# A change to a kernel

A Trainium2 kernel in raw Bass. Each change is traced through the code before it is run; then its result is given, and at the end why.

## The inputs

From the reference program:

~~~python
D_MODEL = 1024
BATCH = 1
SEQ = 128
DEPTH = 2
DEC_BATCH = 1
DEC_SEQ = 256
PAST_LEN = 128
GRID_W = 64
N_EVEN = (DEPTH + 1) // 2
N_ODD = DEPTH // 2
EPS = 1e-6
GN_EPS = 64e-5
ROPE_BASE = 10000.0
Q_BLOCK = 128
H_A = 4
DK_A = 64
DV_A = 128
ALPHA_RANK = 16
GATE_NORM = 16.0
CHUNK = 64
H_B = 8
N_B = 64
W_LORA = 64
A_LORA = 64
G_LORA = 128
H_C = 8
Q_RANK = 256
KV_RANK = 128
NOPE_C = 64
ROPE_C = 32
DV_C = 64
H_D = 4
DH_D = 64
DV_D = 128
N_EXPERTS = 16
N_GROUPS = 4
EXPERTS_PER_GROUP = N_EXPERTS // N_GROUPS
TOP_K = 2
D_FF_EXPERT = 512
MIX_WIDTH = H_A * DV_A + H_B * N_B
EVEN_SPLITS = (H_A * DK_A, H_A * DK_A, H_A * DV_A, H_A * DV_A, 2 * ALPHA_RANK,
               H_B * N_B, H_B * N_B, H_B * N_B, 2 * W_LORA, 2 * A_LORA, G_LORA)
ODD_SPLITS = (Q_RANK, KV_RANK, ROPE_C, H_D * 2 * DH_D, H_D * 2 * DH_D, H_D * DV_D)
EVEN_COLS = sum(EVEN_SPLITS)
ODD_COLS = sum(ODD_SPLITS)
kernel_name = 'hybrid_diffusion_prefix_trunk_step'
~~~

The reference program's inputs, by name, type and shape:

~~~text
x_prompt: float32 [1, 128, 1024]
x_sample: float32 [1, 256, 1024]
state_gla: float32 [1, 1, 2, 4, 64, 128]
state_rwkv: float32 [1, 1, 2, 8, 64, 64]
cache_mla_ckv: float32 [1, 1, 128, 128]
cache_mla_krope: float32 [1, 1, 128, 32]
cache_diff_k: float32 [1, 1, 4, 2, 128, 64]
cache_diff_v: float32 [1, 1, 4, 128, 128]
c: float32 [1, 1024]
c_ctx: float32 [1024]
norm_g: float32 [2, 2, 1024]
w_mod: float32 [2, 1024, 6144]
b_mod: float32 [2, 6144]
ev_w_in: float32 [1, 1024, 3488]
gla_a_up: float32 [1, 2, 16, 256]
gla_a_b: float32 [1, 2, 256]
gla_o_g: float32 [1, 128]
rw_w0: float32 [1, 2, 512]
rw_w2: float32 [1, 2, 64, 512]
rw_a0: float32 [1, 2, 512]
rw_a2: float32 [1, 2, 64, 512]
rw_g2: float32 [1, 128, 512]
rw_kk: float32 [1, 512]
rw_ka: float32 [1, 512]
rw_rk: float32 [1, 8, 64]
rw_gn_g: float32 [1, 512]
rw_gn_b: float32 [1, 512]
ev_w_out: float32 [1, 1024, 1024]
od_w_in: float32 [1, 1024, 1952]
mla_qa_g: float32 [1, 256]
mla_q_up: float32 [1, 256, 768]
mla_kva_g: float32 [1, 128]
mla_kv_up: float32 [1, 128, 1024]
mla_qn_g: float32 [1, 96]
mla_kn_g: float32 [1, 96]
diff_qn_g: float32 [1, 64]
diff_kn_g: float32 [1, 64]
diff_lam: float32 [1, 4, 64]
diff_subln_g: float32 [1, 128]
od_w_out: float32 [1, 1024, 1024]
moe_w_router: float32 [1024, 16]
moe_b_router: float32 [16]
moe_w_gate: float32 [2, 16, 1024, 512]
moe_w_up: float32 [2, 16, 1024, 512]
moe_w_down: float32 [2, 16, 512, 1024]
~~~

## The kernel

This version passes the check below. Parts that the changes do not touch are left out, as marked.

~~~python
import math
from contextlib import ExitStack
import concourse.bass as bass
from concourse import mybir
F32 = mybir.dt.float32
I32 = mybir.dt.int32
ALU = mybir.AluOpType
ACT = mybir.ActivationFunctionType
AX = mybir.AxisListType
P = 128
D = 1024
KD = D // P
TILES = 3
NTOK = TILES * P
# ... lines 15 to 17 left out
NE = 16
FF = 512
KF = FF // P
SLOTS = 3
# ... lines 22 to 42 left out
NX = (2 * NTOK - NE) // P
ROWS = (NE + NX) * P
# ... lines 45 to 62 left out
def bc(ap, axis, n):
    a = ap.unsqueeze(axis)
    shape = list(a.shape)
    shape[axis] = n
    return a.broadcast_to(shape)
def build(nc, io, known):
    seen = {}
    count = {"pe": 0, "act": 0, "dve": 0, "pool": 0}
    with ExitStack() as ctx:
# ... lines 72 to 74 left out
        def sem(name):
            if name not in sems:
                sems[name] = ctx.enter_context(nc.semaphore(name))
            return sems[name]
        for e in count:
            sem(e)
        def tick(engine, *name):
            count[engine] += 1
            if name:
                seen[name] = (engine, count[engine])
            return sem(engine), 1
        def when(*name):
            engine, value = known.get(name, ("pe", 1)) if known is not None else ("pe", 1)
            if known and name not in known:
                raise KeyError(name)
            return sem(engine), value
        def end(engine, stage):
            seen[("end", engine, stage)] = (engine, count[engine])
# ... lines 93 to 98 left out
        PB = ctx.enter_context(nc.psum_tensor("PB", [P, 8, 512], F32))
        cst = sb("cst", NCONST)
        cols = sb("cols", NCOL)
        x = sb("x", TILES * D)
        hT = sb("hT", KD * NTOK)
        ring = sb("ring", SLOTS * CHUNK)
        gate = sb("gate", 2 * 2 * D)
        modT = sb("modT", 2 * 96)
        mulA = sb("mulA", 4 * KD * 2)
        scT = sb("scT", 16)
        small = sb("small", 256)
        brout = sb("brout", 16)
        wrout = sb("wrout", KD * NE)
# ... lines 112 to 114 left out
        Xd = nc.dram_tensor("dispatched", (ROWS, D), F32, kind="Internal").ap()
        Yd = nc.dram_tensor("expert_out", (ROWS, D), F32, kind="Internal").ap()
        arena_words = 26704
        arena = sb("arena", arena_words)
        def C(name, lo=0, n=None):
            s, w = _C[name]
            return cst[:, s + lo:s + (w if n is None else lo + n)]
        xv = x[:, :].rearrange("p (t d) -> p t d", t=TILES)
        hTv = hT[:, :].rearrange("p (k n) -> p k n", k=KD)
# ... lines 124 to 129 stand in the diff
        def carve(at):
            pos = [at]
# ... lines 132 to 140 left out
        oG = take(2 * 512).rearrange("p (t n) -> p t n", t=2)
# ... lines 142 to 158 left out
        aup = take(512)
        w2 = take(512)
# ... lines 161 to 167 stand in the diff
        xn = tokm.rearrange("p (b c) n -> p b (c n)", b=2)
        take = carve(0)
# ... lines 170 to 191 left out
        xb = take(2 * D).rearrange("p (b d) -> p b d", b=2)
        xT = take(2 * D).rearrange("p (b n) -> p b n", b=2)
# ... lines 194 to 196 left out
        yb = take(2 * D).rearrange("p (b d) -> p b d", b=2)
# ... lines 198 to 200 left out
        yg = slots_x[:, 0:6 * D].rearrange("p (c d) -> p c d", c=6)
        assert 2 * D + 2 * FF == TILES * D
        htok = arena[:, 3 * CHUNK + 2 * D:3 * CHUNK + 2 * D + TILES * D].rearrange("p (t d) -> p t d", t=TILES)
# ... lines 204 to 206 left out
            a, w = _M[name]
            return cmoe[:, a:a + w]
# ... lines 209 to 220 stand in the diff
        stream += [("mix", MIX_OOUT + n, ("outp", 1, n)) for n in range(2)]
        where, landed = {}, {}
        cnt = [0] * SLOTS
        for i, (kind, src, name) in enumerate(stream):
            s = (i if i < first else i - first) % SLOTS
            cnt[s] += 1
            where[name], landed[name] = s, 16 * cnt[s]
        w_land = [sem(f"w_landed{s}") for s in range(SLOTS)]
# ... lines 229 to 240 left out
        half = NE // 2
        per = [sum(1 for n in stream[:first] if where[n[2]] == m) for m in range(SLOTS)]
        per1 = [sum(1 for n in stream[first:] if where[n[2]] == m) for m in range(SLOTS)]
        for n in stream[first:]:
            landed[n[2]] += 16 * half
# ... lines 246 to 250 left out
        for l in range(2):
            ring_base = [16 * (per[m] + l * (half + per1[m])) for m in range(SLOTS)]
            base_loop.append(loop(blk, l * NE, 2, [w_land, w_land1], [ring_base, [16 * half * l] * 3],
                                  (x_land, 16 * half * l), (y_st, 16 * half * l + 16)))
            ext = [sem(f"ext{l}_w_landed{m}") for m in range(3)]
# ... lines 256 to 261 stand in the diff
            owner = [None] * SLOTS
            def load(kind, src, name):
                s = where[name]
# ... lines 265 to 267 left out
                dram = io["w_mod"][src[0], src[1]] if kind == "mod" else io["w_mix"][src]
                sp.dma_start(ring[:, s * CHUNK:(s + 1) * CHUNK], dram).then_inc(w_land[s], 16)
# ... lines 270 to 274 left out
            def experts(l):
# ... lines 276 to 289 left out
                n_extra = nc.sync.value_load(xtab[0:1, 7:8], min_val=0, max_val=NX)
                with sp.If(n_extra > 0):
                    X = extra_loop[l]
                    sp.wait_ge(*steps_of(L, "gu", None, NE - 1))
                    sp.wait_ge(*steps_of(L, "dn", None, NE - 1))
                    with sp.Fori(0, NX) as i:
                        e = nc.sync.value_load(xtab[0:1, bass.ds(i, 1)], min_val=0, max_val=NE - 1)
                        weights(X, l, i, 0, 0, e)
                        sp.wait_ge(*steps_of(X, "xT_p", i, -1))
                        sp.dma_start(xb[:, 0, :], Xd[bass.ds(i * P + NE * P, P), :]).then_inc(X["rows"][0][0], 16)
                sp.wait_ge(*when("y_all", l))
            for item in stream[:first]:
                load(*item)
            experts(0)
            for item in stream[first:]:
# ... lines 305 to 307 left out
        def _(pool):
# ... lines 309 to 323 left out
            def late_rows(g):
                meet(pool, "pool", f"units{g}")
                dma(rowsG, io["rows_gain"].partition_broadcast(P), "ld_late")
# ... lines 327 to 335 stand in the diff
                        if v > 1:
                            pool.wait_ge(*when("t1", *w, v - 1))
# ... lines 338 to 348 stand in the diff
                for h in range(4):
                    r = 64 * (h % 2)
# ... lines 351 to 370 left out
            def experts(l):
                meet(pool, "pool", f"mixer{l}")
                dma(cmoe, io["consts_moe"], "ld_cmoe")
                pool.wait_ge(sem("xd_zero"), 32)
                pool.wait_ge(*when("rows", l))
                for t in range(TILES):
                    pool.wait_ge(*when("htok", l, t))
                    for ch in range(2):
                        pool.indirect_dma_start(
                            Xd, bass.IndirectOffsetOnAxis(ap=rows_i[:, 3 * ch + t:3 * ch + t + 1], axis=0),
# ... lines 381 to 383 left out
                with pool.Fori(0, half) as i:
                    for b in range(2):
                        pool.wait_ge(*steps_of(L, "xT_p", i, b - 2))
                        pool.dma_start(xb[:, b, :], Xd[bass.ds(i * 2 * P + b * P, P), :]).then_inc(x_land[b], 16)
                pool.wait_ge(*when("y_all", l))
                for t in range(TILES):
                    for ch in range(2):
                        pool.indirect_dma_start(
                            yg[:, 3 * ch + t, :], None, Yd,
# ... lines 393 to 420 left out
        def _(pe):
            reader = [None] * 8
            def claim(b, *name):
                if reader[b] is not None:
                    pe.wait_ge(*when(*reader[b]))
                reader[b] = name
            def mm(out, lhsT, rhs, start=True, stop=True, **k):
                return nc.tensor.matmul(out, lhsT, rhs, start=start, stop=stop, **k)
            def tp(out, in_, n=P):
                return nc.tensor.transpose(out, in_, ident[0:n, 0:n])
            def chunk_landed(*name):
                pe.wait_ge(w_land[where[name]], landed[name])
                return slot[where[name]]
            def mod_chunk(l, n, bank):
                w = chunk_landed("modp", l, n)
                claim(bank, "modT", l, n)
                for j in range(4):
                    for k in range(KD):
# ... lines 439 to 448 stand in the diff
                    claim(4 + n % 2, "gate", l, n)
                    mm(PB[:, 4 + n % 2, :], C("ones"), xn[:, 0, 512 * (n % 2):512 * (n % 2) + 512])\
# ... lines 451 to 460 left out
            def project(name, tiles, chunks, width):
                bank = 0
                for n in range(chunks):
                    w = chunk_landed(*name, n)
                    ncol = min(512, width - 512 * n)
                    for i, t in enumerate(tiles):
                        claim(bank % 4, *name, "evac", n, i)
                        for k in range(KD):
                            ins = mm(PB[:, bank % 4, 0:ncol], hTv[:, k, t * P:(t + 1) * P], w[:, k, 0:ncol],
                                     k == 0, k == KD - 1)
                        bank += 1
                        ins.then_inc(*tick("pe", *name, "p", n, i))
                    seen[(*name, n)] = ("pe", count["pe"])
# ... lines 474 to 479 left out
            def gla(g, w, combo):
                u = (g, w)
                for i, d in combo:
                    pe.wait_ge(*when("loT", g, i))
                claim(0, "ga_z", *u)
                for i, d in combo:
                    ins = mm(PB[:, 0, 256 * d:256 * d + 256], loT[0:32, i, 3, :], aup[0:32, 256 * d:256 * d + 256])
# ... lines 487 to 491 left out
                for i, d in combo:
                    inc, rest = (C("le"), C("gt")) if d == 0 else (C("ge"), C("lt"))
                    la = tmpE[0][:, 256 * d:256 * d + 256]
                    mm(PB[:, 1, 256 * d:256 * d + 256], inc, la)
                    mm(PB[:, 2, 256 * d:256 * d + 256], rest, la)
                    for j in range(2):
                        ins = mm(PB[:, 3, 4 * d + 2 * j:4 * d + 2 * j + 2], la[:, 128 * j:128 * j + 128], C("half"))
# ... lines 499 to 508 left out
                for d in range(2):
                    pe.wait_ge(*when("gqkT", *u, d))
                    for h in range(4):
                        r, j = 64 * (h % 2), h // 2
                        ins = mm(PB[:, 6 + h % 2, 256 * d + 128 * j:256 * d + 128 * j + 128],
# ... lines 514 to 516 left out
                for i, d in combo:
                    claim(d, "gout", *u, d)
                    for h in range(4):
                        mm(PB[:, d, 128 * h:128 * h + 128], G4[:, h, 128 * d:128 * d + 128],
                           E[:, i, EV + 128 * h:EV + 128 * h + 128], h == 0, False, skip_group_check=True)
                for n in range(2):
                    for i, d in combo:
# ... lines 524 to 526 left out
                        for j in range(2):
                            mm(PB[r:r + CH, d, 256 * j:256 * j + 256], TT[d][:, j, r:r + CH], SG[:, d, j, :],
                               False, n == 1, skip_group_check=True)
                        claim(2 + d, "gS", *u, d, n)
                        for j in range(2):
                            ins = mm(PB[:, 2 + d, 256 * j:256 * j + 256],
# ... lines 533 to 535 left out
            def rwkv(g, i, d):
                u = (g, i, d)
                inc, exc = (C("le"), C("lt")) if d == 0 else (C("ge"), C("gt"))
                r = 64 * d
                claim(d, "r_zw", *u)
                mm(PB[:, d, :], loT[r:r + 64, i, 0, :], w2[r:r + 64, :]).then_inc(*tick("pe", "zw", *u))
                claim(2 + d, "r_za", *u)
                mm(PB[:, 2 + d, :], loT[r:r + 64, i, 1, :], a2[r:r + 64, :]).then_inc(*tick("pe", "zr", *u))
# ... lines 544 to 546 left out
                mm(PB[:, 4, :], inc, lw)
                claim(5, "e_exc", *u)
                mm(PB[:, 5, :], exc, lw)
                claim(6, "e_wc", *u)
                for j in range(4):
                    ins = mm(PB[:, 6, 2 * j:2 * j + 2], lw[:, 128 * j:128 * j + 128], C("half"))
                ins.then_inc(*tick("pe", "rcum", *u))
# ... lines 554 to 559 stand in the diff
                    claim(p, "TT", *u, p)
                    f = (2 * hf + p) * 128
                    for a in range(4):
                        ins = tp(PB[:, p, 128 * a:128 * a + 128], tokm[:, a, f:f + 128])
                    ins.then_inc(*tick("pe", "tT", *u, p))
                for p in range(2):
                    pe.wait_ge(*when("TT", *u, p))
                    T = TT[p]
                    for b in range(2):
                        r = 64 * b
                        claim(2 + 2 * p + b, "G", *u, p)
                        for a in range(2):
                            ins = mm(PB[:, 2 + 2 * p + b, 256 * a:256 * a + 256], T[r:r + 64, 2 + a, :], T[r:r + 64, 0:2, :])
                    ins.then_inc(*tick("pe", "gram", *u, p))
                    for b in range(2):
                        r, bank = 64 * b, (6 if p == 0 else 0) + b
# ... lines 576 to 582 stand in the diff
                            pe.wait_ge(*when("XT0", *u, p))
                        else:
                            pe.wait_ge(*when("X", *u, p, v - 1))
                        pe.wait_ge(*when("LJ", *u, p, v))
                        claim(6 + p, "T1", *u, p, v)
                        for b in range(2):
                            h = 2 * p + b
                            ins = mm(PB[:, 6 + p, 128 * b:128 * b + 128], LJ4[:, h, :], X4[:, h, :])
                        ins.then_inc(*tick("pe", "t1", *u, p, v))
                    for p in range(2):
# ... lines 593 to 595 left out
                        if v < 5:
                            claim(6 + p, "X", *u, p, v)
                            for b in range(2):
                                h = 2 * p + b
                                ins = mm(PB[:, 6 + p, 256 + 128 * b:384 + 128 * b], XT4[:, h, :], T14[:, h, :])
                            ins.then_inc(*tick("pe", "dx", *u, p, v))
                        claim(p, "XT", *u, p, v)
                        for b in range(2):
# ... lines 604 to 611 stand in the diff
                        if n:
                            pe.wait_ge(*when("S", *u, p, 0))
                        claim(2 + p, "RH", *u, p, n)
                        for b in range(2):
                            h = 2 * p + b
                            V = E[:, i, EVB + (4 * hf + h) * 64:EVB + (4 * hf + h + 1) * 64]
                            mm(PB[r:r + CH, 2 + p, 64 * b:64 * b + 64], G4[:, h, 256 + r:256 + r + CH], V, b == 0, False,
                               skip_group_check=True)
                        mm(PB[r:r + CH, 2 + p, 0:128], TT[p][:, 0, r:r + CH], SR[:, d, 2 * hf + p, :], False, True,
                           skip_group_check=True).then_inc(*tick("pe", "rh", *u, p, n))
                    claim(4, "Y", *u, n)
                    for h in range(4):
                        V = E[:, i, EVB + (4 * hf + h) * 64:EVB + (4 * hf + h + 1) * 64]
                        mm(PB[r:r + CH, 4, 64 * h:64 * h + 64], G4[:, h, 384 + r:384 + r + CH], V, h == 0, False,
                           skip_group_check=True)
                    for p in range(2):
                        mm(PB[r:r + CH, 4, 128 * p:128 * p + 128], TT[p][:, 1, r:r + CH], SR[:, d, 2 * hf + p, :],
                           False, False, skip_group_check=True)
                    for p in range(2):
# ... lines 631 to 634 left out
                        for b in range(2):
                            h = 2 * p + b
                            ins = mm(PB[r:r + CH, p, 64 * b:64 * b + 64], XT4[:, h, r:r + CH], RH[:, 64 * h:64 * h + 64],
                                     skip_group_check=True)
                        ins.then_inc(*tick("pe", "uu", *u, p, n))
                    for p in range(2):
                        pe.wait_ge(*when("U", *u, p, n))
                        claim(6 + p, "S", *u, p, n)
                        f = (2 * hf + p) * 128
                        mm(PB[:, 6 + p, 0:128], tokm[r:r + CH, 2, f:f + 128], UU[r:r + CH, 128 * p:128 * p + 128],
                           True, False, skip_group_check=True)
                        mm(PB[:, 6 + p, 0:128], tokm[r:r + CH, 3, f:f + 128], E[r:r + CH, i, EVB + f:EVB + f + 128],
                           False, True, skip_group_check=True).then_inc(*tick("pe", "su", *u, p, n))
                    for h in range(4):
                        ins = mm(PB[r:r + CH, 4, 64 * h:64 * h + 64], G4[:, h, 128 + r:128 + r + CH],
# ... lines 650 to 658 left out
            def even_out(g, i, t):
                pe.wait_ge(sem("ld_late"), 32 * (g + 1))
                claim(5, "omix", g, i)
                mm(PB[:, 5, :], loT[:, i, 2, :], g2w).then_inc(*tick("pe", "gm", g, i))
                mixed_T(("omix", g, i), lambda k: (oG if k < 4 else yR)[:, i, 128 * (k % 4):128 * (k % 4) + 128], t, 0)
# ... lines 664 to 670 left out
            def router(l):
# ... lines 672 to 676 left out
                for t in range(TILES):
                    for k in range(KD):
                        ins = mm(PB[:, 0, 16 * t:16 * t + 16], hTv[:, k, t * P:(t + 1) * P],
                                 wrout[:, 16 * k:16 * k + 16], k == 0, k == KD - 1)
# ... lines 681 to 691 left out
                for t in range(TILES + 1):
                    for q in range(t):
                        ins = mm(PB[:, 1, 16 * t:16 * t + 16], M("ones"), mask[:, 16 * q:16 * q + 16], q == 0,
                                 t == TILES and q == t - 1)
                    if t < TILES:
                        mm(PB[:, 1, 16 * t:16 * t + 16], M("earlier"), mask[:, 16 * t:16 * t + 16], t == 0, True)
# ... lines 698 to 734 left out
            def experts(l):
# ... lines 736 to 755 left out
                with pe.If(n_extra > 0):
                    X = extra_loop[l]
                    for step in ("hT_v", "y_a", "y_v"):
                        pe.wait_ge(*steps_of(L, step, None, NE - 1))
# ... lines 760 to 765 left out
            def odd_keys_queries():
# ... lines 767 to 785 left out
                for kt in range(4):
                    pe.wait_ge(*when("cqT", [0, 3, 1, 2][kt]))
                    for b in range(2):
                        claim(2 + b, "k_raw", kt)
                        ins = mm(PB[:, 2 + b, :], ckT[:, kt, :], kvup[:, 512 * b:512 * b + 512])
# ... lines 791 to 810 left out
            def attend():
# ... lines 812 to 825 left out
                def scores(u):
                    q, kk, vs, n = operands(u)
                    claim(u % 2, "prob", u)
                    mm(PB[:, u % 2, 0:128 * n], q, kk).then_inc(*tick("pe", "sc", u))
# ... lines 830 to 836 left out
                def values(u):
# ... lines 838 to 841 left out
                    for k, v in enumerate(vs):
                        ins = mm(PB[:, 4 + u % 2, 0:w], probT[:, u % 2, k, :], v, k == 0, k == len(vs) - 1)
# ... lines 844 to 858 left out
            pe.wait_ge(*when("scT"))
            for n in range(EARLY_MODS):
                mod_chunk(0, n, n % 2)
            norm(0, 0)
            for g, tiles in enumerate(((0,), (1, 2))):
# ... lines 864 to 877 left out
                    lora_T(g, i)
                for w, combo in enumerate(COMBOS[g]):
# ... lines 880 to 887 stand in the diff
                for i, t in enumerate(tiles):
                    even_out(g, i, t)
                end("pe", f"out_g{g}")
            for l in range(2):
# ... lines 892 to 904 left out
                project(("outp", l), (0, 1, 2), 2, D)
# ... lines 906 to 911 left out
        def _(act):
            def step(ins, *name):
                ins.then_inc(*tick("act", *name))
                act.wait_ge(sem("act"), count["act"])
# ... lines 916 to 942 left out
            def gla(g, w):
# ... lines 944 to 948 left out
                fn(t1, t1, ACT.Ln, "ln", *u, bias=1.0)
# ... lines 950 to 957 left out
            def rwkv(g, i, d):
# ... lines 959 to 968 left out
                for hf in range(2):
                    w = (g, i, d, hf)
                    act.wait_ge(*when("tT", *w, 0))
                    if hf:
# ... lines 973 to 1000 left out
            def store(L, i, c, b, row):
# ... lines 1002 to 1006 left out
                act.dma_start(Yd[row, :], yb[:, b, :]).then_inc(L["stores"][0][b], 16)
            def experts(l):
# ... lines 1009 to 1018 left out
                for n in (NE - 2, NE - 1):
                    store(L, None, n, n % 2, slice(n * P, (n + 1) * P))
                n_extra = nc.scalar.value_load(xtab[0:1, 7:8], min_val=0, max_val=NX)
                with act.If(n_extra > 0):
                    X = extra_loop[l]
                    for b in range(2):
                        act.wait_ge(*loads_of(L, y_st[b], L["stores"][1], None, NE - 2 + b))
                    with act.Fori(0, NX) as i:
                        rows_copy(X, i, 0, 0)
                        silu(X, i, 0, 0)
                        store(X, i, 0, 0, bass.ds(i * P + NE * P, P))
                    act.wait_ge(*loads_of(X, X["stores"][0][0], X["stores"][1], None, NX - 1))
                for b in range(2):
                    act.wait_ge(*loads_of(L, y_st[b], L["stores"][1], None, NE - 2 + b))
                fn(small[:, 254:255], small[:, 75:76], ACT.Copy, "y_all", l)
# ... lines 1034 to 1046 stand in the diff
                    fn(E[:, i, EGL:EGL + 128], E[:, i, EGL:EGL + 128], ACT.Sigmoid, "lora", g, i)
                    root("kk", g, i)
                for w, combo in enumerate(COMBOS[g]):
                    gla(g, w)
                    for i, d in combo:
# ... lines 1052 to 1056 left out
            for l in range(2):
# ... lines 1058 to 1089 left out
                for t in range(TILES):
# ... lines 1091 to 1094 left out
                    seen[("htok", l, t)] = ("act", count["act"])
# ... lines 1096 to 1099 left out
        def _(dve):
            V = nc.vector
            def step(ins, *name):
                ins.then_inc(*tick("dve", *name))
                dve.wait_ge(sem("dve"), count["dve"])
# ... lines 1105 to 1113 left out
            def red(out, a, *name, op=ALU.add):
                step(V.tensor_reduce(out, a, AX.X, op), *name)
            def rstd(n, scale, eps, *name):
                ts(small[:, 0:n], small[:, 0:n], scale, eps, ALU.mult, ALU.add, "var", *name)
# ... lines 1118 to 1120 left out
            def mod_chunk(l, n, bank):
                dve.wait_ge(*when("modp", l, n))
                tt(modTv[:, l, 4 * n:4 * n + 4, :], PB[:, bank, 0:8].rearrange("p (j c) -> p j c", c=2),
                   bc(cols[:, COL_BM + 48 * l + 4 * n:COL_BM + 48 * l + 4 * n + 4], 2, 2), ALU.add, "modT", l, n)
                for s in range(2):
                    if n == 6 * s + 3:
# ... lines 1127 to 1136 stand in the diff
                    if n > 1:
                        dve.wait_ge(*when("spread", l, n - 2))
                    col = modTv[:, l, 24 * s + 16 + 4 * h:24 * s + 20 + 4 * h, c]
                    tt(xn[:, 0, 512 * h:512 * h + 512].rearrange("p (j n) -> p j n", j=4), bc(ident, 1, 4), bc(col, 2, P),
# ... lines 1141 to 1144 left out
            def gate_copy(l, n):
                s, c, h = n // 4, n // 2 % 2, n % 2
                dve.wait_ge(*when("spread", l, n))
                cp(gatev[:, c, s, 512 * h:512 * h + 512], PB[:, 4 + n % 2, :], "gate", l, n)
            def norm(l, s):
                cp(small[:, 72:73], small[:, 70:71], "norm_in", l, s)
                dve.wait_ge(*when("sq", l, s, TILES - 1))
                r = rstd(TILES, 1.0 / D, EPS, "norm", l, s)
# ... lines 1153 to 1156 left out
                for t in range(TILES):
                    cond = 0 if t == 0 else 1
                    dve.wait_ge(*when("xnT", l, s, t, 0))
                    for k in range(4):
                        ts(hTv[:, k, t * P:(t + 1) * P], PB[:, 6, 128 * k:128 * k + 128],
                           mulAv[:, l, s, k, cond:cond + 1], modTv[:, l, 24 * s + k, cond:cond + 1],
                           ALU.mult, ALU.add, *(("hT", l, s, t, 0) if k == 3 else ()))
# ... lines 1164 to 1174 left out
            def prepare(g, i):
# ... lines 1176 to 1185 left out
                tt(h8(kk), h8(kk), bc(r, 2, 64), ALU.mult)
# ... lines 1187 to 1189 left out
            def gla(g, w, combo, done):
# ... lines 1191 to 1193 left out
                tt(la, PB[:, 0, :], R(rowsE, "gla_a_b"), ALU.add, "ga_z", *u)
                dve.wait_ge(*when("ln", *u))
                stt(la, la, 0.0, t1, ALU.min, ALU.subtract, "la", *u)
                dve.wait_ge(*when("g_exp", *u))
                for i, d in combo:
# ... lines 1199 to 1206 left out
                for d in range(2):
                    m = C("le") if d == 0 else C("ge")
                    for b in range(2):
                        tt(G4[:, b:4:2, 128 * d:128 * d + 128],
                           PB[:, 6 + b, 256 * d:256 * d + 256].rearrange("p (j n) -> p j n", j=2), bc(m, 1, 2),
                           ALU.mult, *(("gatt", *u) if b and d else ()))
                for n in range(2):
                    for i, d in combo:
                        c = n if d == 0 else 1 - n
                        dve.wait_ge(*when("gu", *u, d, n))
                        tt(tmpE[1].rearrange("p (j n) -> p j n", j=2), PB[:, 2 + d, :].rearrange("p (j n) -> p j n", j=2),
                           bc(C("bdg"), 1, 2), ALU.mult)
                        for j in range(2):
                            q = 16 + 4 * d + 2 * j + c
                            stt(SG[:, d, j, :], SG[:, d, j, :], small[:, q:q + 1],
                                tmpE[1][:, 256 * j:256 * j + 256], ALU.mult, ALU.add, *(("gS", *u, d, n) if j else ()))
                for i, d in combo:
                    if i not in done:
                        cp(oG[:, i, :], PB[:, d, :], "gout", *u, d)
                        done.add(i)
                    else:
                        tt(oG[:, i, :], oG[:, i, :], PB[:, d, :], ALU.add, "gout", *u, d)
            def rwkv(g, i, d, first):
# ... lines 1230 to 1232 left out
                tt(tmpE[0], PB[:, d, :], R(rowsE, "rw_w0", 512 * d, 512), ALU.add, "r_zw", *u)
                dve.wait_ge(*when("zr", *u))
                tt(tmpE[1], PB[:, 2 + d, :], R(rowsE, "rw_a0", 512 * d, 512), ALU.add, "r_za", *u)
# ... lines 1236 to 1240 left out
                stt(tokm[:, 3, :], tmpE[1], -1.0, R(rowsE, "rw_ka"), ALU.add, ALU.mult)
                stt(tokm[:, 3, :], tokm[:, 3, :], 1.0, kb, ALU.add, ALU.mult)
                tt(tokm[:, 3, :], tokm[:, 3, :], tmpE[2], ALU.mult, "tokm", *u)
                lvl, lvl_t = (C("lvl0"), C("lvl1")) if d == 0 else (C("lvl1"), C("lvl0"))
                strict = cst[:, _C["lt" if d == 0 else "gt"][0]:_C["lt" if d == 0 else "gt"][0] + 256]
                for hf in range(2):
                    w = (g, i, d, hf)
                    dve.wait_ge(*when("tT", *w, 1))
                    cp(TB.rearrange("p a n -> p (a n)"), PB[:, 1, :], "TT", *w, 1)
                    for p in range(2):
                        h = slice(2 * p, 2 * p + 2)
                        dve.wait_ge(*when("gram", *w, p))
                        tt(G4[:, h, :].rearrange("p h (a n) -> p (h a) n", a=2),
                           PB[:, 2 + 2 * p:4 + 2 * p, :].rearrange("p h (a n) -> p (h a) n", a=2),
                           bc(strict, 1, 4), ALU.mult, "G", *w, p)
                        dve.wait_ge(*when("gramL", *w, p))
                        b0 = 6 if p == 0 else 0
                        tt(T14[:, h, :], PB[:, b0:b0 + 2, 0:128], bc(lvl_t[:, 0:128], 1, 2), ALU.mult, "X0", *w, p)
# ... lines 1259 to 1265 stand in the diff
                            if v < 5:
                                dve.wait_ge(*when("dx", *w, p, v))
                                tt(X4[:, h, :], X4[:, h, :], PB[:, 6 + p, 256:512].rearrange("p (h n) -> p h n", h=2),
                                   ALU.subtract, "X", *w, p, v)
# ... lines 1270 to 1277 stand in the diff
                        for p in range(2):
                            dve.wait_ge(*when("rh", *w, p, n))
                            ts(RH[r:r + CH, 128 * p:128 * p + 128], PB[r:r + CH, 2 + p, 0:128], -1.0, None, ALU.mult, None,
                               "RH", *w, p, n)
                        for p in range(2):
                            j = 2 * hf + p
                            dve.wait_ge(*when("su", *w, p, n))
                            tmp = SG_tmp[:, 128 * p:128 * p + 128]
                            tt(tmp, SR[:, d, j, :], PB[:, 6 + p, 0:128], ALU.add)
                            stt(SR[:, d, j, :], tmp, small[:, 32 + 2 * j + c:33 + 2 * j + c], C("bdr"), ALU.mult, ALU.mult,
                                "S", *w, p, n)
                        dve.wait_ge(*when("yy", *w, n))
                        yo = yR[r:r + CH, i, 256 * hf:256 * hf + 256]
                        if first:
# ... lines 1292 to 1297 stand in the diff
                tt(tmp, o, o, ALU.mult)
                red(small[:, 0:4], h8(tmp, 4))
                r = rstd(4, 1.0 / 128, EPS, "og", g, i)
                tt(h8(o, 4), h8(o, 4), bc(r, 2, 128), ALU.mult)
                tt(h8(o, 4), h8(o, 4), bc(R(rowsG, "gla_o_g"), 1, 4), ALU.mult)
# ... lines 1303 to 1306 left out
                tt(h8(y), h8(y), bc(small[:, 8:16], 2, 64), ALU.subtract)
# ... lines 1308 to 1310 left out
                tt(h8(y), h8(y), bc(r, 2, 64), ALU.mult)
                tt(y, y, R(rowsG, "rw_gn_g"), ALU.mult)
                tt(y, y, R(rowsG, "rw_gn_b"), ALU.add)
                tt(h8(tmp), h8(E[:, i, EVB:EVB + 512]), bc(bon[:, i, :], 2, 64), ALU.mult)
                tt(y, y, tmp, ALU.add)
# ... lines 1316 to 1322 left out
            def residual(l):
                bank = 0
                for n in range(2):
                    for t in range(TILES):
# ... lines 1327 to 1331 left out
                        tt(xs, xs, tmp, ALU.add)
                        bank += 1
            def route(l):
# ... lines 1335 to 1346 left out
                tie = bc(C("tie").rearrange("p (e j) -> p e j", e=4), 1, 12)
                dve.wait_ge(sem("ld_router"), 32)
                dve.wait_ge(*when("scores", l))
                tt(v16(sel), v16(s), bc(brout[:, :], 1, TILES), ALU.add)
                tt(v44(c1), bc(v4(sel), 2, 4), bc(v4(sel), 3, 4), ALU.is_gt)
                tt(v44(c2), bc(v4(sel), 2, 4), bc(v4(sel), 3, 4), ALU.is_equal)
                tt(v44(c2), v44(c2), tie, ALU.mult)
                tt(c1, c1, c2, ALU.add)
# ... lines 1355 to 1358 left out
                tt(v44(c1[:, 0:48]), bc(v4(gsc), 2, 4), bc(v4(gsc), 3, 4), ALU.is_gt)
                tt(v44(c2[:, 0:48]), bc(v4(gsc), 2, 4), bc(v4(gsc), 3, 4), ALU.is_equal)
                tt(v44(c2[:, 0:48]), v44(c2[:, 0:48]), tie[:, 0:TILES], ALU.mult)
                tt(c1[:, 0:48], c1[:, 0:48], c2[:, 0:48], ALU.add)
                red(grank[:, 0:12], c1[:, 0:48].rearrange("p (g j) -> p g j", j=4))
                ts(grank[:, 0:12], grank[:, 0:12], 0.5, None, ALU.is_lt, None)
                tt(v4(mask), v4(mask), bc(grank[:, 0:12], 2, 4), ALU.mult, "mask", l)
# ... lines 1366 to 1368 left out
                tt(v16(gw), v16(gw), bc(rec[:, 0:TILES], 2, 16), ALU.mult)
                dve.wait_ge(sem("ld_cmoe"), 16 * (l + 1))
                tri = M("tri16").rearrange("p (e j) -> p e j", e=16)
                tt(big.rearrange("p (t e j) -> p t e j", t=TILES, e=16), bc(v16(mask), 2, 16), bc(tri, 1, TILES), ALU.mult)
# ... lines 1373 to 1380 left out
                tt(xbk, xbk, ov, ALU.add)
                tt(big[:, 0:256].rearrange("p (e j) -> p e j", e=16), bc(xbk, 1, 16), tri, ALU.mult)
                red(off, big[:, 0:256].rearrange("p (e j) -> p e j", e=16))
                tt(cum, off, xbk, ALU.add)
                ts(ov, off, float(CAP), float((NE - 1) * P), ALU.mult, ALU.add)
                tt(ov, ov, M("row0"), ALU.subtract)
                ts(ge, PB[:, 1, 0:48], CAP - 0.5, None, ALU.is_ge, None)
                tt(v16(row), PB[:, 1, 0:48].rearrange("p (t e) -> p t e", e=16), bc(M("row0"), 1, TILES), ALU.add,
# ... lines 1389 to 1420 left out
            def experts(l):
# ... lines 1422 to 1437 left out
                with dve.If(n_extra > 0):
                    X = extra_loop[l]
                    for b in range(2):
                        dve.wait_ge(*loads_of(L, y_st[b], L["stores"][1], None, NE - 2 + b))
# ... lines 1442 to 1471 left out
            def odd_prepare():
# ... lines 1473 to 1509 left out
                for kt in range(4):
# ... lines 1511 to 1517 left out
                    cp(hv[:, :, 64:96], bc(kr, 1, 8))
# ... lines 1519 to 1545 left out
            def attend():
# ... lines 1547 to 1558 left out
                def out(u):
# ... lines 1560 to 1569 left out
                    else:
                        tt(rec, rec, small[:, 62:63], ALU.mult)
                        stt(o, PB[:, 4 + u % 2, 0:128], rec, o, ALU.mult, ALU.add, "ov", u)
# ... lines 1573 to 1588 left out
            step(V.memset(zeros, 0.0), "zeros")
# ... lines 1590 to 1594 left out
            for n in range(EARLY_MODS):
                mod_chunk(0, n, n % 2)
            norm(0, 0)
# ... lines 1598 to 1604 stand in the diff
                    step(V.memset(RH, 0.0))
                    step(V.memset(UU, 0.0))
                else:
# ... lines 1608 to 1621 left out
                done, done_y = set(), set()
                for w, combo in enumerate(COMBOS[g]):
                    gla(g, w, combo, done)
# ... lines 1625 to 1632 stand in the diff
                        dve.wait_ge(*when("state_out_p", d))
                        cp(stg[:, d, :], PB[:, d, :], "state_out", d)
# ... lines 1635 to 1656 left out
def constants():
# ... lines 1658 to 1660 left out
    c = np.zeros((P, NCONST), np.float32)
# ... lines 1662 to 1678 left out
    put("one", 1.0)
    m = np.zeros((P, NMOE), np.float32)
    for name, v in (("earlier", a < b), ("ones", 1.0), ("row0", np.arange(NE) * P), ("extra", np.arange(80) // 16),
# ... lines 1682 to 1696 left out
def layout(i):
    import numpy as np
    def blocks(w):
        n = -(-w.shape[1] // 512) * 512
        w = np.concatenate([w, np.zeros((w.shape[0], n - w.shape[1]), w.dtype)], 1) if n != w.shape[1] else w
        return w.reshape(KD, P, n // 512, 512).transpose(2, 1, 0, 3).reshape(n // 512, P, CHUNK)
# ... lines 1703 to 1706 left out
    a["x"] = np.concatenate([i["x_prompt"].reshape(1, P, D), i["x_sample"].reshape(2, P, D)], 0)
# ... lines 1708 to 1711 left out
    for l in range(2):
        for m, n in enumerate(("moe_w_gate", "moe_w_up")):
            a[f"w_moe{l}{m}"] = i[n][l].reshape(NE, KD, P, FF).transpose(0, 2, 1, 3).reshape(NE, P, CHUNK)
        a[f"w_moe{l}2"] = i["moe_w_down"][l].reshape(NE, KF, P, D).transpose(0, 2, 1, 3).reshape(NE, P, CHUNK)
# ... lines 1716 to 1721 left out
    a["w_router"] = i["moe_w_router"].reshape(KD, P, NE).transpose(1, 0, 2).reshape(P, KD * NE)
# ... lines 1723 to 1755 left out
~~~

## The check

Each version is built for the chip and then run in the instruction-level simulator with its race detector on. The run must end, and the outputs must be finite and agree with the reference within bounds. A version can fail by a data race, a semaphore race, a deadlock, NaN or inf, wrong values, a read of memory that it has not written, or a refusal by the build. The simulator fills memory that was never written with NaN and refuses most reads of bytes that still belong to an earlier tile.

## Change 1, to the kernel above

~~~diff
--- before.py
+++ after.py
@@ -124,6 +124,9 @@
         slot = [ring[:, s * CHUNK:(s + 1) * CHUNK].rearrange("p (k n) -> p k n", k=KD) for s in range(SLOTS)]
         slot_dn = [ring[:, s * CHUNK:(s + 1) * CHUNK].rearrange("p (k n) -> p k n", k=KF) for s in range(SLOTS)]
         gatev = gate[:, :].rearrange("p (c s d) -> p c s d", c=2, s=2)
+        msum = gate[:, 0:3 * D].rearrange("p (b c n) -> p b c n", b=3, c=2)
+        mprod = gate[:, 3 * D:4 * D].rearrange("p (c n) -> p c n", c=2)
+        zeros = gate[:, 3 * D:4 * D]
         modTv = modT[:, :].rearrange("p (l j c) -> p l j c", l=2, c=2)
         mulAv = mulA[:, :].rearrange("p (l s k c) -> p l s k c", l=2, s=2, c=2)
         ident = C("ident")
@@ -161,7 +164,6 @@
         a2 = take(512)
         rowsG = tokm.rearrange("p a n -> p (a n)")[:, 0:NROW_G]
         g2w = tokm[:, 3, :]
-        zeros = oG.rearrange("p t n -> p (t n)")
         TT = (TA, TB)
         tmpE = X4.rearrange("p h n -> p (h n)"), XT4.rearrange("p h n -> p (h n)"), T14.rearrange("p h n -> p (h n)")
         stg = G4
@@ -209,12 +211,14 @@
         def R(rows, name, lo=0, n=None):
             s, w = _R[name]
             return rows[:, s + lo:s + (w if n is None else lo + n)]
-        EARLY_MODS = 4
-        mods_in = [[(0, n) for n in range(EARLY_MODS, 12)], [(1, n) for n in range(12)]]
+        EARLY_MODS, PIECES, LEVELS = 4, 14, 5
+        later = [(0, n) for n in range(EARLY_MODS, 12)] + [(1, n) for n in range(12)]
+        in_group0 = 4 * PIECES // KD
+        mods_in = [later[:in_group0], later[in_group0:]]
         stream = [("mod", (0, n), ("modp", 0, n)) for n in range(EARLY_MODS)]
         for g in range(2):
             stream += [("mix", MIX_EIN + n, ("ein", g, n)) for n in range(7)]
-            stream += [("mod", ln, ("modp", *ln)) for ln in mods_in[g]]
+            stream += [("mod", ln, ("msum", *ln)) for ln in mods_in[g]]
         stream += [("mix", MIX_EOUT + n, ("outp", 0, n)) for n in range(2)]
         first = len(stream)
         stream += [("mix", MIX_OIN + n, ("oin", n)) for n in range(4)]
@@ -256,6 +260,11 @@
             extra_loop.append(loop(steps(f"ext{l}"), 0, 1, [ext], [[0] * 3],
                                    ([sem(f"ext{l}_x_landed")], 0), ([sem(f"ext{l}_y_stored")], 16)))
         COMBOS = [[((0, 0), (0, 1))], [((0, 0), (1, 1)), ((1, 0), (0, 1))]]
+        def summed_before(g, i, d, hf):
+            h = 4 * g + 2 * [u for combo in COMBOS[g] for u in combo].index((i, d)) + hf
+            return later[PIECES * max(h - 1, 0) // KD:PIECES * h // KD]
+        def summed_last(g):
+            return later[PIECES * 3 // KD:in_group0] if g == 0 else later[PIECES * 11 // KD:]
         block = ctx.enter_context(nc.Block())
         @block.sync
         def _(sp):
@@ -327,9 +336,30 @@
                 dma(g2w, io["rw_g2"], "ld_late")
             nc.gpsimd.memset(SG, 0.0).then_inc(*tick("pool", "SG0"))
             nc.gpsimd.memset(SR, 0.0).then_inc(*tick("pool", "SR0"))
-            def level_blocks(g, i, d, hf):
+            def mod_piece(e):
+                if e >= KD * len(later):
+                    return
+                m, k = e // KD, e % KD
+                w = slot[where[("msum", *later[m])]]
+                if k == 0:
+                    pool.wait_ge(w_land[where[("msum", *later[m])]], landed[("msum", *later[m])])
+                    if m > 2:
+                        pool.wait_ge(*when("modp", *later[m - 3]))
+                acc = msum[:, m % 3, :, :]
+                out = mprod if k else acc
+                if summed:
+                    pool.wait_ge(sem("pool"), summed[-1])
+                nc.gpsimd.tensor_tensor(out, bc(w[:, k, :], 1, 2), bc(scT[:, 2 * k:2 * k + 2], 2, 512), ALU.mult)                    .then_inc(*tick("pool"))
+                if k:
+                    pool.wait_ge(sem("pool"), count["pool"])
+                    nc.gpsimd.tensor_tensor(acc, acc, mprod, ALU.add)                        .then_inc(*tick("pool", *(("msum", *later[m]) if k == KD - 1 else ())))
+                summed.append(count["pool"])
+            summed = []
+            def level_blocks(g, i, d, hf, e):
                 lvl = C("lvl0") if d == 0 else C("lvl1")
                 for v in range(1, 6):
+                    if v > 1:
+                        mod_piece(e + v - 2)
                     for p in range(2):
                         w = (g, i, d, hf, p)
                         pool.wait_ge(*when("G", *w))
@@ -338,11 +368,17 @@
                         nc.gpsimd.tensor_tensor(LJ4[:, 2 * p:2 * p + 2, :], G4[:, 2 * p:2 * p + 2, 0:128],
                                                 bc(lvl[:, 128 * v:128 * v + 128], 1, 2), ALU.mult)\
                             .then_inc(*tick("pool", "LJ", *w, v))
+                for k in range(LEVELS - 1, PIECES):
+                    mod_piece(e + k)
             def units(g):
+                e = PIECES * 4 * g
                 for combo in COMBOS[g]:
                     for i, d in combo:
                         for hf in range(2):
-                            level_blocks(g, i, d, hf)
+                            level_blocks(g, i, d, hf, e)
+                            e += PIECES
+            pool.wait_ge(*when("scT"))
+            pool.wait_ge(sem("xd_zero"), 32)
             units(0)
             late_rows(0)
             for d in range(2):
@@ -439,10 +475,14 @@
                         ins = mm(PB[:, bank, 2 * j:2 * j + 2], w[:, k, 128 * j:128 * j + 128], scT[:, 2 * k:2 * k + 2],
                                  k == 0, k == KD - 1)
                 ins.then_inc(*tick("pe", "modp", l, n))
-            fill = [list(m) for m in mods_in]
-            def filler(g):
-                if fill[g]:
-                    mod_chunk(*fill[g].pop(0), 5)
+            def mod_columns(l, n):
+                pe.wait_ge(*when("msum", l, n))
+                claim(5, "modT", l, n)
+                for j in range(4):
+                    for c in range(2):
+                        ins = mm(PB[:, 5, 2 * j + c:2 * j + c + 1], msum[:, later.index((l, n)) % 3, c, 128 * j:128 * j + 128],
+                                 C("one"))
+                ins.then_inc(*tick("pe", "modp", l, n))
             def spread_gates(l):
                 for n in range(8):
                     pe.wait_ge(*when("diag", l, n))
@@ -554,6 +594,8 @@
                 pe.wait_ge(*when("tokm", *u))
                 for hf in range(2):
                     rwkv_half(g, i, d, hf)
+                    for ln in summed_before(g, i, d, hf):
+                        mod_columns(*ln)
             def rwkv_half(g, i, d, hf):
                 u = (g, i, d, hf)
                 for p in range(2):
@@ -576,7 +618,6 @@
                         claim(bank, "X0", *u, p)
                         ins = mm(PB[:, bank, 0:128], T[r:r + 64, 0, :], T[r:r + 64, 2, :])
                     ins.then_inc(*tick("pe", "gramL", *u, p))
-                filler(g)
                 for v in range(1, 6):
                     for p in range(2):
                         if v == 1:
@@ -604,8 +645,6 @@
                             h = 2 * p + b
                             ins = mm(PB[:, p, 128 * b:128 * b + 128], T14[:, h, :], XT4[:, h, :])
                         ins.then_inc(*tick("pe", "dxt", *u, p, v))
-                    if v == 3:
-                        filler(g)
                 for n, c in enumerate((0, 1) if d == 0 else (1, 0)):
                     r = CH * c
                     for p in range(2):
@@ -880,8 +919,8 @@
                     gla(g, w, combo)
                     for i, d in combo:
                         rwkv(g, i, d)
-                while fill[g]:
-                    filler(g)
+                for ln in summed_last(g):
+                    mod_columns(*ln)
                 end("pe", f"units{g}")
                 if g == 0:
                     states_T("state_out", lambda d, j: SR[:, d, j, :], ("S", 0, 0, 1, 1, 1, 1))
@@ -1034,13 +1073,14 @@
             act.wait_ge(sem("ld_const"), 32)
             fn(scT[:, :], cols[:, COL_C:COL_C + 16], ACT.Silu, "scT")
             norm(0, 0)
-            act.wait_ge(*when("zeros"))
-            act.dma_start(Xd.rearrange("(b p) d -> p b d", p=P), bc(zeros, 1, NE + NX)).then_inc(sem("xd_zero"), 16)
-            act.dma_start(Yd[NE * P:ROWS, :].rearrange("(b p) d -> p b d", p=P), bc(zeros, 1, NX)).then_inc(sem("xd_zero"), 16)
             for g, tiles in enumerate(((0,), (1, 2))):
                 if g:
                     meet(act, "act", "out_g0")
                 copies(("ein", g), tiles, 7, EVEN, E)
+                if g == 0:
+                    act.wait_ge(*when("zeros"))
+                    act.dma_start(Xd.rearrange("(b p) d -> p b d", p=P), bc(zeros, 1, NE + NX)).then_inc(sem("xd_zero"), 16)
+                    act.dma_start(Yd[NE * P:ROWS, :].rearrange("(b p) d -> p b d", p=P), bc(zeros, 1, NX)).then_inc(sem("xd_zero"), 16)
                 for i in range(len(tiles)):
                     act.wait_ge(*when("e_ready", g, i))
                     fn(E[:, i, EWL:EWL + 128], E[:, i, EWL:EWL + 128], ACT.Tanh)
@@ -1127,10 +1167,6 @@
                         ng = bc(cols[:, COL_NG + 8 * (2 * l + s):COL_NG + 8 * (2 * l + s) + 8], 2, 2)
                         stt(mulAv[:, l, s, :, :], modTv[:, l, 24 * s + 8:24 * s + 16, :], 1.0, ng, ALU.add, ALU.mult,
                             "mulA", l, s)
-            fill = [list(m) for m in mods_in]
-            def filler(g):
-                if fill[g]:
-                    mod_chunk(*fill[g].pop(0), 5)
             def spread_gates(l):
                 for n in range(8):
                     s, c, h = n // 4, n // 2 % 2, n % 2
@@ -1259,7 +1295,6 @@
                         tt(X4[:, h, :], bc(ident, 1, 2), T14[:, h, :], ALU.subtract)
                         tt(T14[:, h, :], G4[:, h, 0:128], bc(lvl[:, 0:128], 1, 2), ALU.mult)
                         tt(XT4[:, h, :], bc(ident, 1, 2), T14[:, h, :], ALU.subtract, "XT0", *w, p)
-                    filler(g)
                     for v in range(1, 6):
                         for p in range(2):
                             h = slice(2 * p, 2 * p + 2)
@@ -1270,8 +1305,6 @@
                             dve.wait_ge(*when("dxt", *w, p, v))
                             tt(XT4[:, h, :], XT4[:, h, :], PB[:, p, 0:256].rearrange("p (h n) -> p h n", h=2),
                                ALU.subtract, "XT", *w, p, v)
-                        if v == 4:
-                            filler(g)
                     for n in range(2):
                         c = (n, 1 - n)[d]
                         r = CH * c
@@ -1292,6 +1325,8 @@
                             cp(yo, PB[r:r + CH, 4, 0:256], "Y", *w, n)
                         else:
                             tt(yo, yo, PB[r:r + CH, 4, 0:256], ALU.add, "Y", *w, n)
+                    for ln in summed_before(g, i, d, hf):
+                        mod_chunk(*ln, 5)
             def even_out(g, i):
                 dve.wait_ge(sem("ld_late"), 32 * (g + 1))
                 o, y, tmp = oG[:, i, :], yR[:, i, :], tmpE[0]
@@ -1598,7 +1633,6 @@
             for g, tiles in enumerate(((0,), (1, 2))):
                 copies(("ein", g), tiles, 7, EVEN, E)
                 if g == 0:
-                    dve.wait_ge(sem("xd_zero"), 32)
                     dve.wait_ge(sem("ld_even"), 16 * 5)
                     dve.wait_ge(*when("SG0"))
                     dve.wait_ge(*when("SR0"))
@@ -1625,8 +1659,8 @@
                     for i, d in combo:
                         rwkv(g, i, d, i not in done_y)
                         done_y.add(i)
-                while fill[g]:
-                    filler(g)
+                for ln in summed_last(g):
+                    mod_chunk(*ln, 5)
                 end("dve", f"units{g}")
                 if g == 0:
                     for d in range(2):
~~~

### Trace

1. The hunks, in diff order.
- Views: `msum` = `gate` words 0 to 3071 (three slots of 2x512), `mprod` and `zeros` = words 3072 to 4095; `zeros` leaves `oG`.
- Constants: `PIECES` 14, `LEVELS` 5, `later`, `in_group0`, `mods_in`; the stream's late chunks are renamed `msum`.
- New `summed_before` and `summed_last`.
- Pool: `mod_piece`, calls inside and after the level loop, waits on `scT` and `xd_zero`.
- PE: `filler` replaced by `mod_columns` on bank 5; calls after each half and at the end of each group.
- ACT: the two zeroing DMAs move after the group 0 `copies`.
- DVE: `filler` removed, `mod_chunk(*ln, 5)` after each half and at group end, `xd_zero` wait removed.

2. Sizes. `later` has 8 + 12 = 20 chunks, so 160 pieces of KD = 8. Then `in_group0` = 4*14//8 = 7, and `mods_in` holds 7 and 13. Up to `first`, the stream is 4+7+7+7+13+2 = 40 entries, against 4+7+8+7+12+2 = 40 before. `gate` has 2*2*1024 = 4096 words, and the three views fill it exactly.

3. Is `zeros` safe against `mprod`, which shares its bytes? The DVE memset is named `zeros`, ACT waits for it, both DMAs add 16 to `xd_zero`, and Pool runs `pool.wait_ge(sem("xd_zero"), 32)` before its first piece. DVE's removed wait protected `oG`, which no longer holds zeros. `gate_copy` writes `gate` only after `spread`, a PE tick; the printed `spread_gates` bodies use `xn`, which lies over `tokm`. Its call site is in lines left out, so that order is not claimed.

4. Pool pieces. For m=0, k=0 the product goes to `acc`; k=1 waits `summed[-1]`, writes `mprod`, waits its own count, adds and records the count. The eight Q7 cores are not ordered by program order, but each step waits on the Pool semaphore. Operands are SBUF fp32 of shape [128,2,512]; none is PSUM, which GpSimd cannot touch. The last add is ticked as `("msum", l, n)`, the stream's name for the load. The ring's release lines 265 to 267 are left out.

5. Can Pool block the level blocks it feeds in group 0? Half h takes pieces 14h to 14h+13; the four at offsets 0 to 3 come between levels, the rest after.
- h=0: m=0 and 1, no `modp` wait.
- h=1: m=2 starts at piece 16 (no `modp` wait); m=3 starts at 24, offset 10, and waits `modp` of chunk 0.
- h=2: m=4 at 32, offset 4; m=5 at 40, offset 12.
- h=3: m=6 at 48, offset 6.
Every start that waits `modp` is at offset 4 or later, after that half's `LJ` blocks, so PE can finish the half and run `mod_columns`. Pool does not stall PE here.

6. Which chunks does each half finish? `later[PIECES * max(h - 1, 0) // KD:PIECES * h // KD]`:
- h=0: [0:0]. h=1: [0:1]. h=2: [1:3]. h=3: [3:5].
- End of group 0: `summed_last(0)` = later[42//8:7] = [5:7].
- Group 1, unit (0,0), index 0, hf 0: h = 4. The slice is later[42//8:56//8] = [5:7] again.
- h=5: [7:8]. h=11: [17:19]. End of group 1: later[154//8:] = [19:20].
So chunks 5 and 6 are taken twice, by PE (`mod_columns`) and by DVE (`mod_chunk`): once at the end of group 0 and once after half 4. Nothing printed filters the repeat.

7. Is the repeat harmless recomputation? Names decide the wait values. `tick` runs `seen[name] = (engine, count[engine])`, so a second tick under one name overwrites the first. `when` looks the name up in `known`, a table that must come from such a `seen`, since the values for later ticks are needed ahead of them. Hence `when("modp", later[5])` gives PE's count after half 4 of group 1, and `when("modT", later[5])` gives DVE's count from the same place.

8. Following the queues at the end of group 0.
- PE, chunk 5: `msum` of chunk 5 is met by Pool in h=3 (its last piece, 47); `claim(5, ...)` waits `modT` of chunk 4, ticked once by DVE after h=3. The matmuls run and the first `modp` tick fires.
- PE, chunk 6: `claim(5, "modT", l, n)` finds `reader[5]` = `("modT", *later[5])` and waits for its recorded value, DVE's second tick.
- DVE, chunk 5: `dve.wait_ge(*when("modp", l, n))` waits for PE's second tick of chunk 5, which stands after half 4 of group 1 in PE's order.
PE cannot reach group 1 before DVE passes, and DVE cannot pass before PE reaches group 1. Even alone, DVE's wait is for a count that PE can reach only through group 1, whose work needs DVE to go on.

9. Could another engine raise those counts? `sem("pe")` and `sem("dve")` are raised through `tick` by the owning engine's instructions, so no. The cycle does not depend on timing.

10. The remaining places. `mod_columns` writes eight single columns of bank 5 with `start` true; each start clears written-bits of the bank, but no column is accumulated, so the data stands. Had the waits used first ticks, the second read of slots 2 and 0 would have met Pool writing chunks 8 and 9; the hang comes first. In group 0, reuse of a slot is held by `modp` of m-3: chunks 0 to 3 are each ticked once, so no race was found before the stall.

11. Forecast: group 0's halves run, then PE at chunk 6's claim of bank 5 and DVE at chunk 5's `modp` wait hold each other for ever. This is certain on every schedule and stands ahead of any fault in group 1, so the run is expected to end in a deadlock.

Verdict before the run: it deadlocks (chance of passing: 4 in 100).

### Result

The version deadlocked.

~~~text
DeadlockException: Deadlock detected!
simulate(): machine quiescent with 40 timeline(s) still parked — deadlock:
  core 0 I-2936: parked on SemWait { wait: SyncWait { sync_type: semaphore, id: 102, ant_name: Some("dve"), wait_mode: sem_ge_imm, wait_value: Some(411), wait_reg: None }, receive_overhead_ns: 29 }
  core 0 I-715: parked on SemWait { wait: SyncWait { sync_type: semaphore, id: 100, ant_name: Some("pe"), wait_mode: sem_ge_imm, wait_value: Some(232), wait_reg: None }, receive_overhead_ns: 8 }
  core 0 I-7557: parked on SemWait { wait: SyncWait { sync_type: semaphore, id: 102, ant_name: Some("dve"), wait_mode: sem_ge_imm, wait_value: Some(269), wait_reg: None }, receive_overhead_ns: 8 }
  core 0 I-92: parked on SemWait { wait: SyncWait { sync_type: semaphore, id: 100, ant_name: Some("pe"), wait_mode: sem_ge_imm, wait_value: Some(239), wait_reg: None }, receive_overhead_ns: 0 }
[cut]
~~~

## Trying a fix

Steps 6 to 8 found it. The message parks two timelines on `dve` (411, 269) and two on `pe` (232, 239); which belongs to whose wait is not printed, though 411 is likely PE's claim of bank 5. Each chunk needs exactly one taker.

~~~diff
--- before.py
+++ after.py
@@ -263,5 +263,5 @@
         def summed_before(g, i, d, hf):
             h = 4 * g + 2 * [u for combo in COMBOS[g] for u in combo].index((i, d)) + hf
-            return later[PIECES * max(h - 1, 0) // KD:PIECES * h // KD]
+            return later[max(PIECES * max(h - 1, 0) // KD, in_group0 * g):PIECES * h // KD]
         def summed_last(g):
             return later[PIECES * 3 // KD:in_group0] if g == 0 else later[PIECES * 11 // KD:]
~~~

Half 4 now gets `later[7:7]`, half 5 still `[7:8]`, so all 20 chunks are taken once and PE and DVE stay in step. Pool's waits on m-3 in group 1 fall either after that half's `LJ` blocks or on chunks finished in an earlier half. What remains is a race or slot fault in left-out lines, such as ring release or the place of `spread_gates`, which the deadlock may have hidden. Chance of passing: 85 in 100.

The patched version passed the check.

The run confirms the one-line cure; the patched version was not run on a chip. With `in_group0 * g` as floor, half 4 gets an empty slice and no chunk is left out. Nothing of the change is given up and no wait is added. That 411 is likely PE's claim of bank 5 stays a guess: the pass does not show which wait it was. The printed code shows no other place to mend.

## Why change 1 failed

The rule comes from the code: `seen[name] = (engine, count[engine])` keeps one count per name, so a later tick replaces an earlier one and every wait by that name asks for the later count. In the kernel before the change, `fill[g].pop(0)` took each chunk once. A chip would hang too (not run): the waits are in the program, and the Trainium skill lists unsatisfiable semaphore waits among hang causes.

The trace in hindsight. The forecast of a deadlock was right, and steps 6 to 8 decided it.

Step 10 is partly false: "would have met Pool writing chunks 8 and 9". Chunk 9 starts at piece 72, offset 2 of half 5, after Pool's waits for that half's `G`, which follow PE's second reads. Only chunk 8, starting at piece 64 (offset 8 of half 4), could overlap, and only possibly; not run. The patched version has no second read, hence no such fault.

Step 7 inferred how `known` is filled, on lines left out; the deadlock agrees with it. The call site of `spread_gates` is not printed; the patched version's pass shows no fault from it.

To carry over. When work is split over slices by a running index across groups, with a separate tail slice per group, list every slice at the group boundary. Where waits are looked up by name and the last tick decides the count, look for names ticked more than once, and check that every wait by such a name can be met at its last count.
